# A change to a kernel

A Trainium2 kernel in raw Bass. Each change is traced through the code before it is run; then its result is given, and at the end why.

## The inputs

From the reference program:

~~~python
D_MODEL = 1024
BATCH = 1
SEQ = 256
DEPTH = 2
CTX_LEN = 256
GRID_W = 64
A_HEADS = 4
A_HD = 64
A_VD = 2 * A_HD
A_QK = A_HEADS * 2 * A_HD
A_VW = A_HEADS * A_VD
M_HEADS = 4
M_QK = 64
M_V = 128
M_QKW = M_HEADS * M_QK
M_VW = M_HEADS * M_V
G_HEADS = 4
G_HD = 128
G_W = G_HEADS * G_HD
CONV_K = 5
BRANCH_W = 512
D_FF = 4 * D_MODEL
CHUNK = 64
Q_BLOCK = 128
ROPE_BASE = 10000.0
EPS = 1e-6
IN_SPLITS = (A_QK, A_QK, A_VW,
             M_QKW, M_QKW, M_VW, M_VW, 4 * M_HEADS,
             G_W, G_W, G_W, G_W, 4 * G_HEADS,
             3 * D_MODEL)
D_IN = sum(IN_SPLITS)
kernel_name = 'hybrid_diffattn_mlstm_gdn_dit_trunk'
_drawn_inputs = setup_inputs
def setup_inputs(seed: int = 0) -> dict:
    key = jax.random.key(seed)
    ks = jax.random.split(key, 24)
    f32 = jnp.float32
    def nrm(k, shape, scale):
        return jax.random.normal(k, shape, f32) * scale
    dt = jnp.exp(jax.random.uniform(ks[15], (DEPTH, 2, G_HEADS), f32, math.log(1e-3), math.log(1e-1)))
    return {
        'x': nrm(ks[0], (BATCH, SEQ, D_MODEL), 1.0),
        'c': nrm(ks[1], (BATCH, D_MODEL), 1.0),
        'ctx': nrm(ks[2], (BATCH, CTX_LEN, D_MODEL), 1.0),
        'c_ctx': nrm(ks[3], (D_MODEL,), 1.0),
        'w_ada': nrm(ks[4], (DEPTH, D_MODEL, 6 * D_MODEL), 0.5 * D_MODEL ** -0.5),
        'b_ada': nrm(ks[5], (DEPTH, 6 * D_MODEL), 0.02),
        'norm_gains': 1.0 + nrm(ks[6], (DEPTH, 4, D_MODEL), 0.02),
        'w_in': nrm(ks[7], (DEPTH, D_MODEL, D_IN), D_MODEL ** -0.5),
        'b_in': nrm(ks[8], (DEPTH, D_IN), 0.02),
        'a_lambda': nrm(ks[9], (DEPTH, 4, A_HD), 0.1),
        'a_norm': 1.0 + nrm(ks[10], (DEPTH, A_VD), 0.02),
        'm_fbias': jnp.linspace(3.0, 6.0, M_HEADS, dtype=f32)[None, None, :] + nrm(ks[11], (DEPTH, 2, M_HEADS), 0.1),
        'm_norm': 1.0 + nrm(ks[12], (DEPTH, M_HEADS, M_V), 0.02),
        'g_conv': nrm(ks[13], (DEPTH, CONV_K, 3 * G_W), CONV_K ** -0.5),
        'g_alog': jnp.log(jax.random.uniform(ks[14], (DEPTH, 2, G_HEADS), f32, 1.0, 16.0)),
        'g_dtbias': dt + jnp.log(-jnp.expm1(-dt)),
        'g_norm': 1.0 + nrm(ks[16], (DEPTH, G_HD), 0.02),
        'w_branch': nrm(ks[17], (DEPTH, 3, BRANCH_W, D_MODEL), BRANCH_W ** -0.5),
        'w_out': nrm(ks[18], (DEPTH, D_MODEL, D_MODEL), D_MODEL ** -0.5),
        'w_ff1': nrm(ks[19], (DEPTH, D_MODEL, D_FF), D_MODEL ** -0.5),
        'w_ff2': nrm(ks[20], (DEPTH, D_FF, D_MODEL), D_FF ** -0.5),
    }
def setup_inputs(seed=0):
    import zlib
    import numpy as np
    out = dict(_drawn_inputs(seed))
    spreads = {}
    factors = {'a_lambda': 4.987, 'a_norm': 8.0, 'm_norm': 8.0, 'g_norm': 8.0}
    for name, (base, spread) in spreads.items():
        noise = np.random.default_rng([zlib.crc32(name.encode()), seed]).standard_normal(out[name].shape)
        drawn = base * np.exp(spread * noise) if base else spread * noise
        out[name] = __import__('jax').numpy.asarray(drawn.astype(out[name].dtype))
    for name, factor in factors.items():
        out[name] = (out[name] * factor).astype(out[name].dtype)
    return out
~~~

## The kernel

This version passes the check below. Parts that the changes do not touch are left out, as marked.

~~~python
import math
from contextlib import ExitStack
import numpy as np
import concourse.bass as bass
from concourse import mybir
F32 = mybir.dt.float32
BF16 = mybir.dt.bfloat16
U8 = mybir.dt.uint8
ALU = mybir.AluOpType
ACT = mybir.ActivationFunctionType
AX_X = mybir.AxisListType.X
P = 128
DEPTH, DM, CTX, LAT = 2, 1024, 256, 256
TOK = CTX + LAT
KD = DM // P
NT = TOK // P
HEADS, A_HD, M_QK, M_V, G_HD = 4, 64, 64, 128, 128
CONV_K, D_FF, GRID_W = 5, 4096, 64
FT = D_FF // P
EPS = 1e-6
LEVELS = 7
RING = 4
CW = 2048
# ... lines 24 to 27 left out
B_ADA, R_C = 64, 112
# ... lines 29 to 34 stand in the diff
    ident = np.eye(P, dtype=np.float32)
    tri_f = (k[:, None] <= k[None, :]).astype(np.float32)
# ... lines 37 to 44 left out
    inv_freq = np.float32(10000.0) ** (-np.arange(0, half, 2, dtype=np.float32) / np.float32(half))
    tok = np.arange(LAT)
# ... lines 47 to 59 stand in the diff
        blk = k >> lv
# ... lines 61 to 63 left out
def plan():
    segs, chunks, where, gaps, beside = [], [], {}, {}, {}
    taken = {"act": 0, "dve": 0}
    def chunk(l, kind, i):
        chunks.append([l, kind, i, None])
        return len(chunks) - 1
    def seg(l, kind, i, c, engine, bank=None, evacuated=True):
        n = len(segs)
        if evacuated:
            taken[engine] += 1
        if bank is None:
            bank = len([s for s in segs if s[4] < 2 and s[1] != "ff2"]) % 2
        segs.append((l, kind, i, c, bank,
                     engine if evacuated else None, taken[engine]))
        if c is not None:
            chunks[c][3] = n
        where.setdefault((l, kind), []).append(n)
        return n
    def group(l, kind, engine, order=range(4), bank=None):
        for i in order:
            if i % 2 == 0:
# ... lines 85 to 102 stand in the diff
        count = 0
# ... lines 104 to 127 stand in the diff
                for nb in range(2):
                    bg = chunk(l, "bg", (b, 2 * half + nb))
# ... lines 130 to 133 left out
        for nb in range(4):
# ... lines 135 to 137 left out
        for n in range(16):
            c = chunk(l, "ff1", n)
            for i in range(2):
                seg(l, "ff1", 2 * n + i, c, "act")
        for nb in range(4):
# ... lines 143 to 149 stand in the diff
                 const_f, const_b, const_m, out):
    SEGS, CHUNKS, WHERE, IN_GAP, BESIDE = plan()
    def tokens(l):
        return (0, TOK) if l < DEPTH - 1 else (CTX, LAT)
    with ExitStack() as stack:
        def sb(name, shape, dt=F32):
            return stack.enter_context(nc.sbuf_tensor(name, shape, dt))
# ... lines 157 to 168 stand in the diff
        cm = sb("cm", [P, 2, LEVELS, P], U8)
        ones = sb("ones", [P, P])
        cols1 = sb("cols1", [P, DEPTH, P])
        cols2 = sb("cols2", [P, DEPTH, P])
# ... lines 173 to 177 left out
        xt = sb("xt", [P, KD, TOK])
        ht = sb("ht", [P, KD, TOK])
        ring = sb("ring", [P, RING, CW])
        arena = sb("arena", [P, 19480])
        work = sb("work", [P, 18, 512])
        def part(at, n):
            return arena[:, at:at + n]
        gq = part(0, 2048).rearrange("p (h t) -> p h t", h=4)
        gk = part(2048, 2048).rearrange("p (h t) -> p h t", h=4)
# ... lines 187 to 196 left out
        aq, ak, av = gq, gk, gk_tok
        hidden = part(0, 16384).rearrange("p (f t) -> p f t", f=FT)
        ot_of = {1: part(0, 4096).rearrange("p (k t) -> p k t", k=KD), 3: work[:, 0:8, :]}
# ... lines 200 to 206 left out
        silu_c = sb("silu_c", [P, 2, KD])
        ada = sb("ada", [P, 2, 48, 2])
        mod_scale = sb("mod_scale", [P, 2, KD, 2])
        out_gate = sb("out_gate", [P, 2, KD, 2])
# ... lines 211 to 221 left out
        gstate = sb("gstate", [P, 2, HEADS, G_HD])
        row_buf = sb("row_buf", [P, 8, P])
# ... lines 224 to 230 stand in the diff
        mstate = gstate[:, :, :, :].rearrange("p d h c -> p (d h c)")[:, 0:4 * (M_V + 1)]\
            .rearrange("p (d i c) -> p d i c", d=2, i=2)
        amax = sb("amax", [P, 2, 8])
        post_stat = sb("post_stat", [P, NT, HEADS])
        names = (
# ... lines 236 to 245 stand in the diff
            "ml_small ml_rows ml_exp ml_cols ml_ecol ml_arg ml_decay ml_qk ml_p ml_qb ml_qg ml_kw ml_num "
# ... lines 247 to 251 left out
        S = {n: sem(n) for n in names}
# ... lines 253 to 255 left out
        block = stack.enter_context(nc.Block())
# ... lines 257 to 266 left out
        def compact(a, lv):
            return a.rearrange("p (h b s) -> p h b s", h=HEADS, s=2 ** lv)
        def sofar(counts, l):
# ... lines 270 to 275 stand in the diff
            return WHERE[(l, kind)][i]
        def token_tiles(l):
            t0, n = tokens(l)
# ... lines 279 to 283 left out
        def attn_units(l):
# ... lines 285 to 290 stand in the diff
            return bank[3][:, 129 * i:129 * i + 129]
        @block.sync
        def _(sp):
            sp.dma_start(cf[:, :], const_f).then_inc(S["consts_in"], 16)
# ... lines 295 to 350 left out
        def _(pool):
            steps = [0]
            def link(ins):
                steps[0] += 1
                ins.then_inc(S["pool_step"], 1)
                pool.wait_ge(S["pool_step"], steps[0])
# ... lines 357 to 359 left out
            for l in range(DEPTH):
# ... lines 361 to 364 left out
                pool.dma_start(fdt_bias[:, l, 8:16], flat(g_dtbias[l])).then_inc(S["params_in"], 16)
# ... lines 366 to 378 stand in the diff
# ... lines 379 to 382 left out
                for j in range(8):
                    t0, n = seg_tokens(l, "gq" if j < 4 else "gk")
# ... lines 385 to 392 left out
                for p in range(4):
# ... lines 394 to 399 left out
                    for d in range(2):
                        pool.wait_ge(G[d]["neg"], g + 1)
                        keys = four(gk_tok[:, CHUNK_OF[d][p], :])
                        for tile, at in ((6, 12), (7, 4)):
# ... lines 404 to 409 stand in the diff
# ... lines 410 to 418 left out
# ... lines 419 to 424 stand in the diff
# ... lines 425 to 428 left out
                    nc.gpsimd.tensor_tensor(merged[:, cc, 0:n], merged[:, cc, 0:n], gated[j % 2][:, 0:n],
# ... lines 430 to 439 stand in the diff
            def link(ins):
                steps[0] += 1
                ins.then_inc(S["act_step"], 1)
                act.wait_ge(S["act_step"], steps[0])
# ... lines 444 to 449 stand in the diff
                    return
                act.wait_ge(S["dense_ready"], n + 1)
# ... lines 452 to 460 stand in the diff
# ... lines 461 to 478 left out
                elif kind == "bg":
# ... lines 480 to 483 left out
                    nc.scalar.activation(gate_sig[k % 2][:, 0:tn], ps[:, 0:tn], ACT.Sigmoid,
# ... lines 485 to 498 stand in the diff
            act.wait_ge(S["ones_set"], 1)
            act.wait_ge(S["masks_ready"], 1)
            for l in range(DEPTH):
                act.wait_ge(S["cols_psum"], 2 * l + 1)
                nc.scalar.copy(cols1[:, l, :], bank[2 + 2 * l][:, 0:P]).then_inc(S["cols_ready"], 1)
                act.wait_ge(S["cols_psum"], 2 * l + 2)
                nc.scalar.copy(cols2[:, l, 0:98], bank[3 + 2 * l][:, 0:98]).then_inc(S["cols_ready"], 1)
            act.wait_ge(S["cols_ready"], 4)
            nc.scalar.activation(silu_c[:, :, :].rearrange("p a k -> p (a k)"), cols1[:, 0, R_C:R_C + 16],
                                 ACT.Sigmoid).then_inc(S["csig"], 1)
            for k in range(KD):
                act.wait_ge(S["xtr_psum"], k + 1)
                nc.scalar.copy(xt[:, k, :], bank[4 + k % 4][:, :]).then_inc(S["xtr_ready"], 1)
            act.wait_ge(S["lam_sum"], 1)
            nc.scalar.activation(lam2[:, :, :], lam2[:, :, :], ACT.Exp).then_inc(S["lam_exp"], 1)
# ... lines 514 to 533 stand in the diff
            def modulate(l, which):
# ... lines 535 to 541 stand in the diff
                        cond = 1 if a < CTX else 0
                        last = nc.scalar.activation(ht[:, k, a:a + CTX], work[:, k, a - t0:a - t0 + CTX], ACT.Identity,
                                                    scale=mod_scale[:, s, k, cond:cond + 1],
                                                    bias=ada[:, l % 2, 24 * s + k, cond:cond + 1])
                    last.then_inc(S["h_ready"], 1)
            eps_col = sb("eps_col", [P, 2])
            link(nc.scalar.activation(eps_col[:, 0:1], ones[:, 0:1], ACT.Copy, scale=EPS))
            for l in range(DEPTH):
                if l == 0:
# ... lines 551 to 556 stand in the diff
                nc.scalar.activation(beta[:, :, :], gates[:, :, 24:32], ACT.Exp, scale=-1.0)
                nc.scalar.activation(egate[:, :, :], egate[:, :, :], ACT.Ln, bias=1.0).then_inc(S["gates_exp"], 1)
                def conv_sigmoid(j):
                    t0, n = seg_tokens(l, "gq" if j < 4 else "gk")
# ... lines 561 to 564 left out
                def l2_root(j):
                    t0, n = seg_tokens(l, "gq" if j < 4 else "gk")
# ... lines 567 to 569 left out
# ... lines 570 to 576 stand in the diff
# ... lines 577 to 652 left out
                for k in range(steps_a):
# ... lines 654 to 657 left out
                    for j in range(32 // steps_a // 2 * k, 32 // steps_a // 2 * (k + 1)):
                        dense(l, "bg", [j])
# ... lines 660 to 665 stand in the diff
                norm(l, 2)
# ... lines 667 to 671 left out
        def _(dve):
            steps = [0]
            def link(ins):
                steps[0] += 1
                ins.then_inc(S["dve_step"], 1)
# ... lines 677 to 682 stand in the diff
            def take(n):
# ... lines 684 to 686 left out
# ... lines 687 to 693 stand in the diff
                                                  cols1[:, l, at:at + 2].unsqueeze(2).broadcast_to((P, 2, 2)), ALU.add)
                elif kind == "gate":
                    ins = nc.vector.tensor_tensor(gates[:, :, :], ps[:, 0:128].rearrange("p (t c) -> p t c", t=NT),
# ... lines 697 to 743 left out
            nc.vector.tensor_reduce(lam2[:, :, :], lam_prod, op=ALU.add, axis=AX_X).then_inc(S["lam_sum"], 1)
# ... lines 745 to 754 left out
            def normed(l, which):
                t0, n = (0, TOK) if which == 0 else tokens(l)
                root_to_rstd(l, which)
                for k in range(KD):
                    nc.vector.tensor_tensor(work[:, k, 0:n], xt[:, k, t0:t0 + n], rstd[:, 0:n], ALU.mult)\
                        .then_inc(S["scaled_ready"], 1)
# ... lines 761 to 786 stand in the diff
                two = lambda a: a.unsqueeze(1).broadcast_to((P, NT, a.shape[1]))
# ... lines 788 to 801 left out
                nc.vector.tensor_scalar(nbeta[:, :, :], beta[:, :, :], -1.0, None, ALU.mult).then_inc(S["gates_ready"], 1)
# ... lines 803 to 844 left out
                for p in range(4):
# ... lines 846 to 885 left out
                    for lv in range(1, LEVELS):
# ... lines 887 to 889 left out
                        for d in range(2):
# ... lines 891 to 893 left out
                            if lv < LEVELS - 1:
                                dve.wait_ge(G[d]["t"], (LEVELS - 2) * g + lv)
                                nc.vector.copy_predicated(parity(slot(d, 4), lv, d), mask(1 - d, d),
                                                          compact(bank[4 * d + 3][:, 0:256], lv)).then_inc(G[d]["tout"], 1)
# ... lines 898 to 903 stand in the diff
                        t = CHUNK_OF[d][p]
                        dve.wait_ge(G[d]["v"], g + 1)
# ... lines 906 to 960 left out
                for u, (d, t) in enumerate(UNITS):
# ... lines 962 to 986 left out
                    if gives:
# ... lines 988 to 995 left out
                        nc.vector.tensor_tensor(work[:, 1, 256:512], bank[6][:, 0:256], work[:, 0, 256:512], ALU.mult)\
# ... lines 997 to 1002 stand in the diff
# ... lines 1003 to 1024 left out
                    ins.then_inc(S["ml_state"], 1)
                    if gives:
# ... lines 1027 to 1032 stand in the diff
                    dve.wait_ge(S["rope_psum"], n + 1)
                    link(nc.vector.tensor_tensor(dst, dst, cos_t, ALU.mult))
                    link(nc.vector.tensor_tensor(work[:, 4, 0:256], bank[4 + j % 2][:, 0:256], sin_t, ALU.mult))
                    nc.vector.tensor_tensor(dst, dst, work[:, 4, 0:256], ALU.add).then_inc(S["rope_out"], 1)
# ... lines 1037 to 1083 left out
        def _(pe):
# ... lines 1085 to 1093 left out
            def dense(l, kind, idx=None):
                for n in WHERE[(l, kind)] if idx is None else [WHERE[(l, kind)][k] for k in idx]:
                    segment(n)
            def segment(n, start=0, end=4):
                l, kind, i, ch, bk, engine, _ = SEGS[n]
                ps = bank[bk]
# ... lines 1100 to 1106 stand in the diff
                if kind == "ada":
                    for k in range(2 * start, 2 * end):
                        last = mm(ps[0:2, 0:256], silu_c[:, :, k], w[:, k, :], start=k == 0, stop=k == KD - 1)
                elif kind == "adat":
                    evacuated(pe, seg_of(l, "ada", i))
# ... lines 1112 to 1117 stand in the diff
# ... lines 1118 to 1127 left out
                                      start=k == 0, stop=k == KD - 1)
# ... lines 1129 to 1134 stand in the diff
                    b, cc = i
# ... lines 1136 to 1157 left out
                nc.tensor.transpose(bank[2 + 2 * l][:, 0:P], rows1[:, l, :], ident).then_inc(S["cols_psum"], 1)
                nc.tensor.transpose(bank[3 + 2 * l][:, 0:98], rows2[0:98, l, :], ident[0:98, 0:98]).then_inc(S["cols_psum"], 1)
# ... lines 1160 to 1162 left out
            for k in range(KD):
# ... lines 1164 to 1167 left out
                last.then_inc(S["xtr_psum"], 1)
            pe.wait_ge(S["xtr_ready"], KD)
            pe.wait_ge(S["masks_ready"], 1)
# ... lines 1171 to 1189 stand in the diff
                    if j >= 2:
                        pe.wait_ge(S["l2_root"], 8 * l + j - 1)
# ... lines 1192 to 1197 stand in the diff
                    dense(l, "gz", [h])
# ... lines 1199 to 1345 left out
                for u, (d, t) in enumerate(UNITS):
# ... lines 1347 to 1399 left out
# ... lines 1400 to 1405 stand in the diff
                    src = (aq if j < 4 else ak)[:, j % 4, CTX:TOK]
                    if j >= 2:
                        pe.wait_ge(S["rope_out"], 8 * l + j - 1)
                    mm(bank[4 + j % 2][:, 0:LAT], rope_r, src, start=True, stop=True).then_inc(S["rope_psum"], 1)
# ... lines 1410 to 1447 left out
# ... lines 1448 to 1461 stand in the diff
                        last = nc.tensor.transpose(bank[2 + 2 * t + hf][:, q * P:(q + 1) * P],
# ... lines 1463 to 1466 left out
def kernel(**inputs):
# ... lines 1468 to 1476 left out
    for name, a in every:
        arrays[f"in_{name}"] = a
        args.append(nc.dram_tensor(f"in_{name}", a.shape, _mybir.dt.from_np(a.dtype), kind="ExternalInput").ap())
    args.append(nc.dram_tensor("out_0", (1, LAT, DM), F32, kind="ExternalOutput").ap())
# ... lines 1481 to 1483 left out
~~~

## The check

Each version is built for the chip and then run in the instruction-level simulator with its race detector on. The run must end, and the outputs must be finite and agree with the reference within bounds. A version can fail by a data race, a semaphore race, a deadlock, NaN or inf, wrong values, a read of memory that it has not written, or a refusal by the build. The simulator fills memory that was never written with NaN and refuses most reads of bytes that still belong to an earlier tile.

## Change 1, to the kernel above

~~~diff
--- before.py
+++ after.py
@@ -29,6 +29,7 @@
 R_GAIN, R_CONV, R_AN, R_MN, R_GN = 0, 32, 92, 93, 97
 UNITS = [(0, 0), (1, 1), (0, 1), (1, 0), (0, 2), (1, 3), (0, 3), (1, 2)]
 FIRST_VISIT = {0, 1, 4, 5}
+ADA_NOW = 8
 GAPS = 2 * (LEVELS - 1)
 def shape_constants():
     k = np.arange(P)
@@ -47,13 +48,11 @@
     row, col = (tok // GRID_W).astype(np.float32), (tok % GRID_W).astype(np.float32)
     ar, ac = row[:, None] * inv_freq, col[:, None] * inv_freq
     ang = np.concatenate([ar, ar, ac, ac] * 2, axis=-1).T.astype(np.float32)
-    sel = np.zeros((P, HEADS, P), np.float32)
     selp = np.zeros((P, 2, P), np.float32)
     for h in range(HEADS):
-        sel[h, h, :] = 1.0
         selp[h, h // 2, 64 * (h % 2):64 * (h % 2) + 64] = 1.0
     f = np.concatenate([ident, tri_f, tri_b, rope, np.cos(ang), np.sin(ang),
-                        sel.reshape(P, -1), selp.reshape(P, -1)], axis=1).astype(np.float32)
+                        selp.reshape(P, -1)], axis=1).astype(np.float32)
     b = np.stack([ident, (1 - tri_f) * -1e30, (1 - tri_b) * -1e30], axis=1).astype(np.float32)
     m = np.zeros((P, 2, LEVELS, P), np.float32)
     for lv in range(LEVELS):
@@ -85,18 +84,20 @@
                 group.chunk = chunk(l, kind, i // 2)
             n = seg(l, kind, i, group.chunk, engine, bank)
         return n
-    def modulation(l, n, banks=(None, None)):
-        got = [seg(l, "ada", n, chunk(l, "ada", n), "act", banks[0])]
-        if n > 0:
-            got.append(seg(l, "adat", n - 1, None, "dve", banks[1]))
-        return got
+    def columns(block, bank=None):
+        l, n, c = block
+        return seg(l, "adam", n, c, "dve", bank)
+    block = None
     for l in range(DEPTH):
         if l == 0:
-            for n in range(24):
-                modulation(l, n)
-            seg(l, "adat", 23, None, "dve")
+            for n in range(ADA_NOW):
+                seg(l, "ada", n, chunk(l, "ada", n), "act")
+                if n > 0:
+                    seg(l, "adat", n - 1, None, "dve")
+            seg(l, "adat", ADA_NOW - 1, None, "dve")
+        group(l, "gq", "act", [0])
         seg(l, "gate", 0, None, "dve")
-        group(l, "gq", "act")
+        group(l, "gq", "act", [1, 2, 3])
         group(l, "gk", "act")
         group(l, "gv", "act")
         group(l, "gz", "dve")
@@ -104,24 +105,25 @@
         for p in range(4):
             pieces = []
             for q in range(4):
+                if block is not None:
+                    pieces.append([(columns(block, 2 + 4 * (count % 2)), 0, 4)])
+                    count += 1
+                n = ADA_NOW + 4 * p + q
+                block = (l, n, chunk(l, "ada", n))
                 if q < 3:
                     kind, i = (("mqk", "mv", "mo")[(3 * p + q) // 4], (3 * p + q) % 4)
                     n = group(l, kind, "act" if kind == "mo" else "dve", [i], 2 + 4 * (count % 2))
                     count += 1
                     pieces += [[(n, k, k + 1)] for k in range(4)]
-                if l + 1 < DEPTH:
-                    got = modulation(l + 1, 4 * p + q, (2 + 4 * (count % 2), 2 + 4 * ((count + 1) % 2)))
-                    count += len(got)
-                    pieces += [[(got[0], 0, 2)], [(got[0], 2, 4)] + [(n, 0, 4) for n in got[1:]]]
             for x in range(GAPS):
                 gaps[(l, p, x)] = sum(pieces[x * len(pieces) // GAPS:(x + 1) * len(pieces) // GAPS], [])
         for u in range(8):
-            beside[(l, u)] = [group(l, ("aq", "ak", "av")[m // 4], "dve", [m % 4])
-                              for m in range(12 * u // 8, 12 * (u + 1) // 8)]
-            if l + 1 < DEPTH:
-                beside[(l, u)] += modulation(l + 1, 16 + u)
-                if u == 7:
-                    beside[(l, u)].append(seg(l + 1, "adat", 23, None, "dve"))
+            beside[(l, u)] = [columns(block)] if block is not None else []
+            block = (l + 1, u, chunk(l + 1, "ada", u)) if l + 1 < DEPTH else None
+            beside[(l, u)] += [group(l, ("aq", "ak", "av")[m // 4], "dve", [m % 4])
+                               for m in range(12 * u // 8, 12 * (u + 1) // 8)]
+        beside[(l, 8)] = [columns(block)] if block is not None else []
+        block = None
         for b in (2, 1, 0):
             for half in range(2):
                 wb = chunk(l, "wb", (b, half))
@@ -143,7 +145,7 @@
             for kc in range(4):
                 c = chunk(l, "ff2", (nb, kc))
                 for i in range(2):
-                    seg(l, "ff2", (nb, kc, i), c, "act", bank=2 + (2 * nb + i) % 6, evacuated=kc == 3)
+                    seg(l, "ff2", (nb, kc, i), c, "act", bank=2 + (2 * nb + i) % 5, evacuated=kc == 3)
     return segs, chunks, where, gaps, beside
 def hybrid_trunk(nc, x, c, ctx, c_ctx, w_ada, b_ada, norm_gains, w_in, b_in, a_lambda, a_norm,
                  m_fbias, m_norm, g_conv, g_alog, g_dtbias, g_norm, w_branch, w_out, w_ff1, w_ff2,
@@ -157,12 +159,12 @@
         def sem(name):
             return stack.enter_context(nc.semaphore(name))
         bank = [stack.enter_context(nc.psum_tensor(f"bank{i}", [P, 512], F32)) for i in range(8)]
-        cf = sb("cf", [P, 4 * P + 2 * LAT + 6 * P])
+        cf = sb("cf", [P, 4 * P + 2 * LAT + 2 * P])
         ident, tri = cf[:, 0:P], [cf[:, P:2 * P], cf[:, 2 * P:3 * P]]
         rope_r = cf[:, 3 * P:4 * P]
         cos_t, sin_t = cf[:, 512:768], cf[:, 768:1024]
-        sel = [cf[0:4, 1024 + h * P:1024 + (h + 1) * P] for h in range(HEADS)]
-        selp = [cf[0:4, 1536 + i * P:1536 + (i + 1) * P] for i in range(2)]
+        sel = [cf[0:4, h:h + 1].broadcast_to((HEADS, P)) for h in range(HEADS)]
+        selp = [cf[0:4, 1024 + i * P:1024 + (i + 1) * P] for i in range(2)]
         cb = sb("cb", [P, 3, P], BF16)
         ident_b = cb[:, 0, :]
         mask_b = [cb[:, 1 + d, :].unsqueeze(1).broadcast_to((P, HEADS, P)) for d in range(2)]
@@ -224,7 +226,9 @@
         mrow = row_buf[0:4, :, :]
         grow = [mrow[:, 4 * d:4 * d + 3, :] for d in range(2)]
         rstd = row_buf[:, 0:4, :].rearrange("p a c -> p (a c)")
-        ada_rows = sb("ada_rows", [2, 2, 256])
+        ada_sums = sb("ada_sums", [P, 2, 2, 256])
+        ada_product = sb("ada_product", [P, 256])
+        ada_rows = ada_sums[0:2, :, 0, :]
         mmax = sb("mmax", [4, 2])
         mcol = sb("mcol", [P, 16])
         mden = sb("mden", [P, 8])
@@ -236,10 +240,10 @@
             "consts_in params_in rows_in x_in chunk_in0 chunk_in1 chunk_in2 chunk_in3 gatew_in out_stored "
             "ones_set masks_ready pads_set states_zero "
             "dense_ready taken_act taken_dve act_step dve_step pool_step "
-            "vbias_in cols_psum cols_ready csig silu_ready ada_ready "
-            "xtr_psum xtr_ready lam_sum lam_exp lam_ready "
-            "sq_ready sq_used norm_sum norm_root rstd_ready scaled_ready h_ready "
-            "gates_z gates_exp gates_ready gate_segment_done "
+            "vbias_in cols_psum cols_ready csig silu_ready ada_latents ada_context ada_ready "
+            "xtr_psum xtr_ready lam_sum lam_exp "
+            "sq_ready sq_used norm_root scaled_ready h_ready res_scaled res_odd "
+            "gates_z gates_exp gates_ready "
             "conv_done conv_sig conv_out vt_psum vt_out l2_sq l2_sum l2_root l2_out kt_psum kt_out "
             "gz_sig "
             "slots_set "
@@ -270,6 +274,17 @@
             return sum(counts[:l])
         def evacuated(eng, n):
             eng.wait_ge(S["taken_" + SEGS[n][5]], SEGS[n][6])
+        ADA_SEGS = [n for n in range(len(SEGS)) if SEGS[n][1] == "adam"]
+        def modulation_block(eng, l, n):
+            m = [SEGS[s][0::2][:2] == (l, n) for s in ADA_SEGS].index(True)
+            c = SEGS[ADA_SEGS[m]][3]
+            eng.wait_ge(S[f"chunk_in{c % RING}"], 16 * (c // RING + 1))
+            eng.wait_ge(S["dense_ready"], (ADA_SEGS[m - 2] if m >= 2 else seg_of(0, "adat", ADA_NOW - 1)) + 1)
+            return m, ring[:, c % RING, :].rearrange("p (k n) -> p k n", k=KD)
+        def last_columns(l, now):
+            if l == 0:
+                return seg_of(l, "adat") if now else seg_of(l, "adam")
+            return seg_of(l, "adam", ADA_NOW - 1 if now else -1)
         def completed(fill):
             return [n for n, _, to in fill if to == 4]
         def seg_of(l, kind, i=-1):
@@ -285,6 +300,9 @@
             return sum(4 * len(token_tiles(k)) for k in range(l))
         def norm_count(l, which):
             return 4 * l + which
+        def residual_done(eng, n):
+            eng.wait_ge(S["res_ready"], n * KD // 2)
+            eng.wait_ge(S["res_odd"], n * KD // 2)
         def scaled_count(l, which):
             return 2 * KD * l + KD * (which // 2)
         def mlstm_c(i):
@@ -366,13 +384,24 @@
                 pool.dma_start(alog[:, l, :], flat(g_alog[l])).then_inc(S["params_in"], 16)
                 pool.dma_start(lamv[:, l, :, :].rearrange("p a b -> p (a b)"), flat(a_lambda[l])).then_inc(S["params_in"], 16)
             pool.wait_ge(S["consts_in"], 16 * 3)
+            pool.wait_ge(S["silu_ready"], 1)
+            def modulation_sum(l, n):
+                m, w = modulation_block(pool, l, n)
+                acc = ada_sums[:, m % 2, 1, :]
+                link(nc.gpsimd.tensor_scalar(acc, w[:, 0, :], silu_c[:, 1, 0:1], None, ALU.mult))
+                for k in range(1, KD):
+                    link(nc.gpsimd.tensor_scalar(ada_product[:, :], w[:, k, :], silu_c[:, 1, k:k + 1], None, ALU.mult))
+                    ins = nc.gpsimd.tensor_tensor(acc, acc, ada_product[:, :], ALU.add)
+                    if k < KD - 1:
+                        link(ins)
+                ins.then_inc(S["ada_context"], 1)
             for l in range(DEPTH):
                 if l > 0:
                     evacuated(pool, seg_of(l - 1, "av"))
                 for a, at in ((0, M_VC), (1, A_V)):
                     pool.dma_start(v_bias[:, a, :], b_in[l, at:at + 512].partition_broadcast(P)).then_inc(S["vbias_in"], 16)
                 if l > 0:
-                    pool.wait_ge(S["res_ready"], 2 * l * KD)
+                    residual_done(pool, 2 * l)
                 for r in range(3):
                     for s in range(2):
                         nc.gpsimd.memset(raw[:, r, s, 0:2], 0.0)
@@ -404,6 +433,8 @@
                             nc.gpsimd.tensor_tensor(four(slot(d, tile)), keys,
                                                     gecol[d][:, at:at + 4].unsqueeze(2).broadcast_to((P, 4, P)), ALU.mult)\
                                 .then_inc(G[d]["ke"], 1)
+                    for n in range(ADA_NOW + 4 * p, ADA_NOW + 4 * p + 4):
+                        modulation_sum(l, n)
                 def post_squares(b):
                     for j, t in enumerate(token_tiles(l)):
                         n = post_count(l, b) + j
@@ -419,6 +450,9 @@
                         nc.gpsimd.tensor_tensor(work[:, 8 + j % 2, :], oacc[:, t, :], oacc[:, t, :],
                                                 ALU.mult).then_inc(S["post_sq"], 1)
                 post_squares(2)
+                if l + 1 < DEPTH:
+                    for n in range(ADA_NOW):
+                        modulation_sum(l + 1, n)
                 post_squares(1)
                 t0, n = tokens(l)
                 for j in range(16):
@@ -430,10 +464,18 @@
                                             ALU.add).then_inc(S["y_ready"], 1)
                     if cc == 7:
                         pool.wait_ge(S["y_ready"], 16 * l + j + 1)
+                def residual_odd(which):
+                    t0, n = tokens(l)
+                    for k in range(1, KD, 2):
+                        pool.wait_ge(S["res_scaled"], KD * (2 * l + which // 2) + k + 1)
+                        nc.gpsimd.tensor_tensor(xt[:, k, t0:t0 + n], xt[:, k, t0:t0 + n], ot_of[which][:, k, 0:n],
+                                                ALU.add).then_inc(S["res_odd"], 1)
+                residual_odd(1)
                 for f in range(FT):
                     evacuated(pool, seg_of(l, "ff1", f))
                     nc.gpsimd.tensor_tensor(hidden[:, f, 0:n], work[:, 8 + f % 2, 0:n], work[:, 8 + f % 2, 0:n],
                                             ALU.mult).then_inc(S["hid_ready"], 1)
+                residual_odd(3)
         @block.scalar
         def _(act):
             steps = [0]
@@ -444,6 +486,15 @@
             def dense(l, kind, idx=None):
                 for n in WHERE[(l, kind)] if idx is None else [WHERE[(l, kind)][k] for k in idx]:
                     take(n)
+            def sublayer_out(l, which, k, ps, n):
+                m = KD * norm_count(l, which) + k
+                act.wait_ge(S["sq_used"], m - 1)
+                nc.scalar.activation(work[:, 8 + k % 2, 0:n], ps[:, 0:n], ACT.Square).then_inc(S["sq_ready"], 1)
+                for a in range(0, n, CTX):
+                    cond = 1 if a + tokens(l)[0] < CTX else 0
+                    ins = nc.scalar.activation(ot_of[which][:, k, a:a + CTX], ps[:, a:a + CTX], ACT.Identity,
+                                               scale=out_gate[:, which // 2, k, cond:cond + 1])
+                ins.then_inc(S["taken_act"], 1)
             def take(n):
                 l, kind, i, _, bk, engine, o = SEGS[n]
                 if engine != "act" and kind != "gz":
@@ -452,9 +503,8 @@
                 ps = bank[bk]
                 t0, tn = seg_tokens(l, kind)
                 if kind == "ada":
-                    if 24 * l + i >= 2:
-                        k = 24 * l + i - 2
-                        act.wait_ge(S["dense_ready"], seg_of(k // 24, "adat", k % 24) + 1)
+                    if i >= 2:
+                        act.wait_ge(S["dense_ready"], seg_of(l, "adat", i - 2) + 1)
                     nc.scalar.copy(ada_rows[:, i % 2, :], ps[0:2, 0:256]).then_inc(S["taken_act"], 1)
                 elif kind in ("gq", "gk", "gv"):
                     j = {"gq": 0, "gk": 4, "gv": 8}[kind] + i
@@ -485,14 +535,16 @@
                                          bias=cols1[:, l, B_BG + 8 * b + cc:B_BG + 8 * b + cc + 1])\
                         .then_inc(S["taken_act"], 1)
                 elif kind == "wo":
-                    nc.scalar.copy(ot_of[1][:, i, 0:tn], ps[:, 0:tn]).then_inc(S["taken_act"], 1)
+                    sublayer_out(l, 1, i, ps, tn)
                 elif kind == "ff1":
                     if FT * l + i >= 2:
                         act.wait_ge(S["hid_ready"], FT * l + i - 1)
                     nc.scalar.activation(work[:, 8 + i % 2, 0:tn], ps[:, 0:tn], ACT.Relu).then_inc(S["taken_act"], 1)
                 elif kind == "ff2" and engine == "act":
                     nb, _, q = i
-                    nc.scalar.copy(ot_of[3][:, 2 * nb + q, 0:tn], ps[:, 0:tn]).then_inc(S["taken_act"], 1)
+                    if 2 * nb + q == 0:
+                        act.wait_ge(S["hid_ready"], FT * (l + 1))
+                    sublayer_out(l, 3, 2 * nb + q, ps, tn)
             def prev_gz(l, i, back):
                 k = 4 * l + i - back
                 return seg_of(k // 4, "gz", k % 4)
@@ -514,20 +566,18 @@
             def norm(l, which):
                 t0, n = (0, TOK) if which == 0 else tokens(l)
                 q = norm_count(l, which)
-                for k in range(KD):
-                    if which in (0, 2):
-                        src = xt[:, k, t0:t0 + n]
-                        if which == 0 and l == 0:
-                            act.wait_ge(S["xtr_ready"], KD)
-                        elif k == 0:
-                            act.wait_ge(S["res_ready"], KD * (2 * l + which // 2))
+                for k in range(KD) if which in (0, 2) else ():
+                    if which == 0 and l == 0:
+                        act.wait_ge(S["xtr_ready"], KD)
                     else:
-                        src = ot_of[which][:, k, 0:n]
-                        if k == 0:
-                            evacuated(act, seg_of(l, "wo" if which == 1 else "ff2"))
+                        before = 2 * l + which // 2 - 1
+                        if k % 2 == 0:
+                            act.wait_ge(S["res_ready"], before * KD // 2 + k // 2 + 1)
+                        else:
+                            act.wait_ge(S["res_odd"], before * KD // 2 + k // 2 + 1)
                     if KD * q + k >= 2:
                         act.wait_ge(S["sq_used"], KD * q + k - 1)
-                    nc.scalar.activation(work[:, 8 + k % 2, 0:n], src, ACT.Square).then_inc(S["sq_ready"], 1)
+                    nc.scalar.activation(work[:, 8 + k % 2, 0:n], xt[:, k, t0:t0 + n], ACT.Square).then_inc(S["sq_ready"], 1)
                 act.wait_ge(S["sq_used"], KD * q + KD)
                 nc.scalar.activation(rstd[:, 0:n], bank[7][:, 0:n], ACT.Sqrt, bias=eps_col[:, 0:1],
                                      scale=1.0 / DM).then_inc(S["norm_root"], 1)
@@ -535,7 +585,9 @@
                 t0, n = (0, TOK) if which == 0 else tokens(l)
                 s = which // 2
                 if which == 0:
-                    act.wait_ge(S["ada_ready"], l + 1)
+                    act.wait_ge(S["ada_ready"], 2 * l + 1)
+                else:
+                    act.wait_ge(S["ada_ready"], 2 * l + 2)
                 for k in range(KD):
                     act.wait_ge(S["scaled_ready"], scaled_count(l, which) + k + 1)
                     for a in range(t0, t0 + n, CTX):
@@ -551,6 +603,7 @@
                     dense(l, "ada")
                 norm(l, 0)
                 modulate(l, 0)
+                dense(l, "gq", [0])
                 act.wait_ge(S["gates_z"], l + 1)
                 link(nc.scalar.activation(egate[:, :, :], egate[:, :, :], ACT.Exp, scale=-1.0))
                 nc.scalar.activation(coef[:, 8:16], alog[:, l, :], ACT.Exp)
@@ -570,7 +623,8 @@
                     nc.scalar.activation(work[:, 12 + j % 2, 0:n], bank[6 + j % 2][:, 0:n], ACT.Sqrt,
                                          bias=eps_col[:, 0:1]).then_inc(S["l2_root"], 1)
                 for j in range(12):
-                    dense(l, ("gq", "gk", "gv")[j // 4], [j % 4])
+                    if j > 0:
+                        dense(l, ("gq", "gk", "gv")[j // 4], [j % 4])
                     if j >= 1:
                         conv_sigmoid(j - 1)
                     if j >= 4:
@@ -660,6 +714,7 @@
                     act.wait_ge(S["at_wt"], g + 1)
                     nc.scalar.copy(work[:, 4 * (g % 2) + 3, 0:nk], bank[4][:, 0:nk]).then_inc(S["at_wtout"], 1)
                 post_roots(0)
+                act.wait_ge(S["ada_ready"], 2 * l + 2)
                 dense(l, "bg", range(16, 24))
                 dense(l, "wo")
                 norm(l, 1)
@@ -677,6 +732,19 @@
                 dve.wait_ge(S["dve_step"], steps[0])
             four = lambda a: a.rearrange("p (h c) -> p h c", h=4)
             wide = lambda a, n=P: a.unsqueeze(2).broadcast_to((P, 4, n))
+            def modulation_sum(l, n, start=0, end=KD):
+                m, w = modulation_block(dve, l, n)
+                acc = ada_sums[:, m % 2, 0, :]
+                for k in range(start, end):
+                    if k == 0:
+                        ins = nc.vector.tensor_scalar(acc, w[:, k, :], silu_c[:, 0, k:k + 1], None, ALU.mult)
+                    else:
+                        ins = nc.vector.scalar_tensor_tensor(out=acc, in0=w[:, k, :], scalar=silu_c[:, 0, k:k + 1],
+                                                             in1=acc, op0=ALU.mult, op1=ALU.add)
+                    if k < KD - 1:
+                        link(ins)
+                    else:
+                        ins.then_inc(S["ada_latents"], 1)
             def dense(l, kind, idx=None):
                 for n in WHERE[(l, kind)] if idx is None else [WHERE[(l, kind)][k] for k in idx]:
                     take(n)
@@ -687,7 +755,7 @@
                 dve.wait_ge(S["dense_ready"], n + 1)
                 ps = bank[bk]
                 t0, tn = seg_tokens(l, kind)
-                if kind == "adat":
+                if kind in ("adat", "adam"):
                     at = B_ADA + 2 * i
                     ins = nc.vector.tensor_tensor(ada[:, l % 2, 2 * i:2 * i + 2, :],
                                                   ps[:, 0:4].rearrange("p (j a) -> p j a", a=2),
@@ -761,26 +829,27 @@
             def residual(l, which):
                 t0, n = tokens(l)
                 root_to_rstd(l, which)
+                evacuated(dve, seg_of(l, "wo" if which == 1 else "ff2"))
                 ot = ot_of[which]
+                done = KD * (2 * l + which // 2)
                 for k in range(KD):
-                    for a in range(0, n, CTX):
-                        cond = 1 if a + t0 < CTX else 0
-                        link(nc.vector.scalar_tensor_tensor(out=ot[:, k, a:a + CTX], in0=ot[:, k, a:a + CTX],
-                                                            scalar=out_gate[:, which // 2, k, cond:cond + 1],
-                                                            in1=rstd[:, a:a + CTX], op0=ALU.mult, op1=ALU.mult))
-                    nc.vector.tensor_tensor(xt[:, k, t0:t0 + n], xt[:, k, t0:t0 + n], ot[:, k, 0:n], ALU.add)\
-                        .then_inc(S["res_ready"], 1)
-                dve.wait_ge(S["res_ready"], KD * (2 * l + which // 2 + 1))
+                    nc.vector.tensor_tensor(ot[:, k, 0:n], ot[:, k, 0:n], rstd[:, 0:n], ALU.mult).then_inc(S["res_scaled"], 1)
+                    if k % 2 == 1:
+                        dve.wait_ge(S["res_scaled"], done + k)
+                        nc.vector.tensor_tensor(xt[:, k - 1, t0:t0 + n], xt[:, k - 1, t0:t0 + n], ot[:, k - 1, 0:n], ALU.add)\
+                            .then_inc(S["res_ready"], 1)
+                residual_done(dve, 2 * l + which // 2 + 1)
             for l in range(DEPTH):
+                def gain(k):
+                    return cols2[:, l, R_GAIN + 8 * k:R_GAIN + 8 * k + 8].unsqueeze(2).broadcast_to((P, KD, 2))
+                def scale_columns(s):
+                    link(nc.vector.tensor_scalar(mod_scale[:, s, :, :], ada[:, l % 2, 24 * s + 8:24 * s + 16, :], 1.0, None,
+                                                 ALU.add))
+                    return nc.vector.tensor_tensor(mod_scale[:, s, :, :], mod_scale[:, s, :, :], gain(2 * s), ALU.mult)
                 if l == 0:
                     dense(l, "adat")
-                evacuated(dve, seg_of(l, "adat"))
-                for s in range(2):
-                    gain = lambda r: cols2[:, l, R_GAIN + 8 * r:R_GAIN + 8 * r + 8].unsqueeze(2).broadcast_to((P, KD, 2))
-                    link(nc.vector.tensor_scalar(mod_scale[:, s, :, :], ada[:, l % 2, 24 * s + 8:24 * s + 16, :], 1.0, None, ALU.add))
-                    link(nc.vector.tensor_tensor(mod_scale[:, s, :, :], mod_scale[:, s, :, :], gain(2 * s), ALU.mult))
-                    ins = nc.vector.tensor_tensor(out_gate[:, s, :, :], ada[:, l % 2, 24 * s + 16:24 * s + 24, :], gain(2 * s + 1), ALU.mult)
-                ins.then_inc(S["ada_ready"], 1)
+                evacuated(dve, last_columns(l, True))
+                scale_columns(0).then_inc(S["ada_ready"], 1)
                 normed(l, 0)
                 dense(l, "gate")
                 evacuated(dve, seg_of(l, "gate"))
@@ -898,6 +967,8 @@
                             dve.wait_ge(G[d]["u"], k)
                             nc.vector.copy_predicated(parity(slot(d, 3), lv, 1 - d), mask(d, 1 - d),
                                                       compact(bank[4 * d + 1][:, 0:256], lv)).then_inc(G[d]["uout"], 1)
+                        for z in range(4 * (lv - 1), 4 * lv, 2):
+                            modulation_sum(l, ADA_NOW + 4 * p + z // 6, 4 * (z % 6) // 3, 4 * (z % 6 + 2) // 3)
                         for n in completed(IN_GAP[(l, p, 2 * lv - 1)]):
                             take(n)
                     for d in range(2):
@@ -997,6 +1068,8 @@
                             .then_inc(S["ml_p"], 1)
                     for n in BESIDE[(l, u)]:
                         take(n)
+                    if l + 1 < DEPTH:
+                        modulation_sum(l + 1, u)
                     if gives:
                         dve.wait_ge(S["ml_num"], o)
                         num = [bank[4 + 2 * i][:, 0:258].rearrange("p (h c) -> p h c", h=2) for i in range(2)]
@@ -1027,6 +1100,13 @@
                         dve.wait_ge(S["ml_h"], 2 * o)
                     dve.wait_ge(S["ml_state"], g + 1)
                 post(1)
+                evacuated(dve, last_columns(l, False))
+                for s in range(2):
+                    link(nc.vector.tensor_tensor(out_gate[:, s, :, :], ada[:, l % 2, 24 * s + 16:24 * s + 24, :],
+                                                 gain(2 * s + 1), ALU.mult))
+                scale_columns(1).then_inc(S["ada_ready"], 1)
+                for n in BESIDE[(l, 8)]:
+                    take(n)
                 for j in range(8):
                     dst = (aq if j < 4 else ak)[:, j % 4, CTX:TOK]
                     n = 8 * l + j
@@ -1100,7 +1180,7 @@
                 t0, tn = seg_tokens(l, kind)
                 if start == 0:
                     bank_free(n)
-                if ch is not None:
+                if ch is not None and kind != "adam":
                     chunk_arrived(ch)
                     k_of = 4 if kind == "by" else 8
                     w = ring[:, ch % RING, :].rearrange("p (k n) -> p k n", k=k_of)
@@ -1112,6 +1192,14 @@
                     for q in range(2):
                         last = mm(ps[:, 2 * q:2 * q + 2], ada_rows[:, i % 2, q * P:(q + 1) * P], ident[0:2, 0:2],
                                   start=True, stop=True)
+                elif kind == "adam":
+                    m = sum(SEGS[k][1] == "adam" for k in range(n))
+                    pe.wait_ge(S["ada_latents"], m + 1)
+                    pe.wait_ge(S["ada_context"], m + 1)
+                    for q in range(2):
+                        for a in range(2):
+                            last = mm(ps[:, 2 * q + a:2 * q + a + 1], ada_sums[:, m % 2, a, q * P:(q + 1) * P], ones[:, 0:1],
+                                      start=True, stop=True)
                 elif kind == "gate":
                     pe.wait_ge(S["gatew_in"], 32 * (l + 1))
                     for t in range(NT):
@@ -1129,6 +1217,8 @@
                 elif kind in ("gq", "gk", "gv", "gz", "mqk", "mo", "aq", "ak", "bg", "ff1"):
                     q = (i[1] if kind == "bg" else i) % 2
                     for k in range(2 * start, 2 * end):
+                        if i == 0 and kind in ("gq", "ff1"):
+                            pe.wait_ge(S["h_ready"], 2 * KD * l + (KD if kind == "ff1" else 0) + k + 1)
                         last = mm(ps[:, 0:tn], w[:, k, q * P:(q + 1) * P], ht[:, k, t0:t0 + tn],
                                   start=k == 0, stop=k == KD - 1)
                 elif kind == "by":
@@ -1171,19 +1261,19 @@
             pe.wait_ge(S["silu_ready"], 1)
             pe.wait_ge(S["ones_set"], 1)
             def norm(l, which):
-                t0, n = (0, TOK) if which == 0 else tokens(l)
-                q = norm_count(l, which)
                 for k in range(KD):
-                    pe.wait_ge(S["sq_ready"], KD * q + k + 1)
-                    mm(bank[7][:, 0:n], ones[:, :], work[:, 8 + k % 2, 0:n], start=k == 0, stop=k == KD - 1)\
-                        .then_inc(S["sq_used"], 1)
+                    norm_sum(l, which, k)
+            def norm_sum(l, which, k):
+                n = TOK if which == 0 else tokens(l)[1]
+                m = KD * norm_count(l, which) + k
+                pe.wait_ge(S["sq_ready"], m + 1)
+                mm(bank[7][:, 0:n], ones[:, :], work[:, 8 + k % 2, 0:n], start=k == 0, stop=k == KD - 1)\
+                    .then_inc(S["sq_used"], 1)
             for l in range(DEPTH):
                 if l == 0:
-                    for n in range(WHERE[(0, "gate")][0]):
+                    for n in range(WHERE[(0, "gq")][0]):
                         segment(n)
                 norm(l, 0)
-                pe.wait_ge(S["h_ready"], 2 * KD * l + KD)
-                dense(l, "gate")
                 def l2_sum(j):
                     n = seg_tokens(l, "gq" if j < 4 else "gk")[1]
                     pe.wait_ge(S["l2_sq"], 8 * l + j + 1)
@@ -1192,6 +1282,8 @@
                     mm(bank[6 + j % 2][:, 0:n], ones[:, :], work[:, 10 + j % 2, 0:n], start=True, stop=True).then_inc(S["l2_sum"], 1)
                 for j in range(12):
                     dense(l, ("gq", "gk", "gv")[j // 4], [j % 4])
+                    if j == 0:
+                        dense(l, "gate")
                     if 3 <= j < 11:
                         l2_sum(j - 3)
                 for h in range(4):
@@ -1400,6 +1492,8 @@
                     if gives:
                         pe.wait_ge(S["ml_h"], 2 * o)
                 post(1)
+                for n in BESIDE[(l, 8)]:
+                    segment(n)
                 evacuated(pe, seg_of(l, "ak"))
                 evacuated(pe, seg_of(l, "av"))
                 for j in range(8):
@@ -1448,14 +1542,20 @@
                 for j in range(16, 24):
                     dense(l, "bg", [j])
                     dense(l, "by", [j])
-                dense(l, "wo")
-                norm(l, 1)
+                for k in range(KD):
+                    dense(l, "wo", [k])
+                    if k > 0:
+                        norm_sum(l, 1, k - 1)
+                norm_sum(l, 1, KD - 1)
                 norm(l, 2)
-                pe.wait_ge(S["h_ready"], 2 * KD * l + 2 * KD)
                 dense(l, "ff1")
-                dense(l, "ff2")
-                norm(l, 3)
-            pe.wait_ge(S["res_ready"], 2 * DEPTH * KD)
+                for n in range(32):
+                    dense(l, "ff2", [n])
+                    if n >= 8 and n % 8 < 2:
+                        norm_sum(l, 3, 2 * (n // 8 - 1) + n % 8)
+                norm_sum(l, 3, KD - 2)
+                norm_sum(l, 3, KD - 1)
+            residual_done(pe, 2 * DEPTH)
             for t in range(2):
                 for hf in range(2):
                     for q in range(4):
~~~

### Trace

1. Inventory, in diff order.
- `ADA_NOW = 8`; `sel` leaves the constants, so `cf` is 1280 floats and `sel` becomes a broadcast identity column.
- `plan()`: layer 0 keeps 8 `ada`/`adat` blocks; other blocks become `adam` segments (no PE weight read). `gq` 0 goes before `gate`. ff2 banks become `2 + … % 5`.
- Buffers: `ada_sums`, `ada_product`; `ada_rows` aliases `ada_sums[0:2, :, 0, :]`.
- Semaphores: `ada_latents`, `ada_context`, `res_scaled`, `res_odd` added; `norm_sum`, `rstd_ready`, `lam_ready`, `gate_segment_done` dropped.
- Pool: `modulation_sum`, `residual_odd`. ACT: `sublayer_out`, changed norm waits. DVE: `modulation_sum`, new `residual`, split `ada_ready`. PE: `adam`, per-k `h_ready`, interleaved `norm_sum`.

2. Constants. 512 (ident, two tri, rope) + 512 (cos, sin) + 256 (`selp`) = 1280 = `4 * P + 2 * LAT + 2 * P`. `selp` starts at 1024, as sliced. `cf[0:4, h:h+1]` holds 1 in row h and 0 in the other three, so the broadcast equals the old `sel[h]`. Its matmul uses are left out.

3. Space: +4096 and +1024 bytes, −2048 (`ada_rows`), −2048 (`cf`): net +1024 per partition. Several allocations are left out, so no total can be formed.

4. Does PE order match segment order? Layer 0 runs 0 up to `WHERE[(0, "gq")][0]`, then norm, `gq` 0, `gate`, `gq` 1. The plan lists the same. The gate's removed `h_ready` wait is replaced: `gq` 0 waits for `2*KD*l + k + 1` for k = 0..7 first. For ff1, `+KD` and segment 0 cover all eight slices.

5. `adam` arithmetic. Pool and DVE form per-partition sums over k with `silu_c[:, 1, k]` and `silu_c[:, 0, k]`. PE contracts with `ones[:, 0:1]` into `ps[:, 2*q + a]`; a = 0 is latents, matching cond 0. Each column has its own start and nothing accumulates, so the bank-wide bit clear the Trainium skill states for `first_mm` is harmless. All operands sit in SBUF at partition 0; pool touches no PSUM.

6. `ada_sums` reuse. m = 0 and 1 wait for `adat` 7, the last reader of the `ada_rows` alias. m = 2 waits for dense_ready of segment m−2. `SEGS[s][0::2][:2]` is (l, i), so the lookup is right. The order is m 0..15 for layer 0 blocks 8..23, 16..23 for layer 1 blocks 0..7, then layer 1 blocks 8..23.

7. Ring release. PE skips `chunk_arrived` for `adam` but waits for both sums, `m + 1`; dense_ready therefore follows both readers, and the loader's release by `chunks[c][3]` is sound if its unseen line uses that field.

8. Can the gaps deadlock? z runs 0,2,…,22; ranges of k are 0–2, 2–5, 5–8. DVE ends block 0 at lv 2, 1 at lv 3, 2 at lv 5, 3 at lv 6. With p = 0 there are 15 pieces: columns 0 at index 4 falls in gap 3 (lv 2, second), columns 1 at index 9 in gap 7, columns 2 at 14 in gap 11. With p ≥ 1, 16 pieces: indices 0, 5, 10, 15 fall in gaps 0, 4, 8, 11. Every one is at or after the DVE point. Gap 3 and gap 11 need a look: DVE finishes its sums and only then takes gap 2lv−1. PE's place for an odd gap is left out; the DVE order (`u` first, take after) agrees with a gap after `u`.

9. Chunks over p. Counting from A0: A0 0, mqk0 1, A1 2, A2 3, mqk2 4, A3 5, A4 6, A5 7, mv0 8, A6 9, A7 10. A7 needs A4's columns (gap 4), and DVE wants A7 at lv 5. A11 (16) needs chunk 12, whose `mv3` ends by gap 7; wanted at lv 5. Block 3's m−2 is in gap 8 at the latest, before DVE's lv 5 sums. No cycle.

10. Beside. At u, columns of u−1 come first; DVE sums u after the takes. Chunks 22 (A'0) to 35: A'2 needs A'0's columns at u = 1; A'7 (34) needs ak2, finished by ak3 at u = 5. Block 7 goes in `BESIDE[(l, 8)]`, run on PE after `post(1)`. Pool sums n = 0..7 before `post_squares(1)`; n = 7 needs n = 5's columns at u = 6, before `post(1)`. Closed.

11. `ada_product` between blocks: the last add (k = 7) is not linked, and the next block rewrites the buffer at k = 1. Is that a race? The next block's k = 0 multiply is linked. The Trainium skill's GPSIMD reference says each core serves its own 16 partitions and starts N+1 once its share of N is done, so the linked k = 0 completion on all cores follows the add. The same partitions are used by each.

12. Modulation use. 8 blocks × 2 = columns 0..15: shift and scale of s = 0, which `scale_columns(0)` and the bias need. Columns 16..47 feed `out_gate`, scale and shift of s = 1, after `last_columns(l, False)`; ACT waits for `2*l + 2` before `wo` and `modulate(l, 2)`. Layer 1 start waits for adam index 7, taken in `BESIDE[(0, 8)]`. Old-layer readers finished before the residual that precedes each rewrite.

13. `sublayer_out`. m−1 frees `work[:, 8 + k % 2]`. For `wo`, PE runs wo k then sum k−1; ACT evacuates k after sum k−2, so no cycle. For ff2, sums 0,1 follow n = 8,9, then 16,17, 24,25 and the last two at the end; output pairs finish at n = 6,7, 14,15 and so on. Bank 7 accumulates during this; the ff2 banks 2,3,4,5,6,2,3,4 avoid it, so that conflict is excluded. Does Square overwrite `work` rows 8, 9 that pool still reads? `hid_ready >= FT * (l + 1)` at ff2's first output closes it.

14. Residual. `evacuated` on the last `wo`/ff2 orders ACT's writes of `ot` and the out_gate scaling. At k = 1 DVE waits for done+1, so slice 0 is scaled; at k = 7, done+7 covers slice 6. Pool's odd k waits for k+1. Four increments go to each of `res_ready` and `res_odd` per residual. Norm's `before` = 2l for which 2 and 1 for layer 1 which 0: right. `rstd` is rewritten only after all xt slices, hence after all eight scalings.

15. Pool's new `silu_ready` wait precedes the layer loop. The params DMAs are issued before it; `masks_ready`'s setter is left out. The dropped names have no printed use.

16. Weighing: no fault follows from the printed lines. The riskiest new access is the two-engine read of a ring chunk and reuse of `ada_sums`, closed by PE's waits `ada_latents`/`ada_context >= m + 1` together with `modulation_block`'s m−2 wait. Residual doubt is the odd-gap placement on PE and the SBUF total. The forecast is a pass.

Verdict before the run: it passes the check (chance of passing: 77 in 100).

### Result

The version passed the check.

## Why change 1 passed

A near version deadlocked:

~~~text
DeadlockException: Deadlock detected!
simulate(): machine quiescent with 28 timeline(s) still parked — deadlock:
  core 0 I-118: parked on SemWait { wait: SyncWait { sync_type: semaphore, id: 114, ant_name: Some("dense_ready"), wait_mode: sem_ge_imm, wait_value: Some(35), wait_reg: None }, receive_overhead_ns: 0 }
  core 0 I-2445: parked on SemWait { wait: SyncWait { sync_type: semaphore, id: 209, ant_name: Some("gd_m_forward"), wait_mode: sem_ge_imm, wait_value: Some(3), wait_reg: None }, receive_overhead_ns: 8 }
[cut]
~~~

From that version to this one:

~~~diff
--- before.py
+++ after.py
@@ -968,8 +968,8 @@
                             nc.vector.copy_predicated(parity(slot(d, 3), lv, 1 - d), mask(d, 1 - d),
                                                       compact(bank[4 * d + 1][:, 0:256], lv)).then_inc(G[d]["uout"], 1)
+                        for z in range(4 * (lv - 1), 4 * lv, 2):
+                            modulation_sum(l, ADA_NOW + 4 * p + z // 6, 4 * (z % 6) // 3, 4 * (z % 6 + 2) // 3)
                         for n in completed(IN_GAP[(l, p, 2 * lv - 1)]):
                             take(n)
-                        for z in range(4 * (lv - 1), 4 * lv, 2):
-                            modulation_sum(l, ADA_NOW + 4 * p + z // 6, 4 * (z % 6) // 3, 4 * (z % 6 + 2) // 3)
                     for d in range(2):
                         t = CHUNK_OF[d][p]
~~~

The tight place is the first `adam` segment. With `p` = 0 there are 15 pieces; its `columns` piece is index 4, and gap 3 holds indices 3 and 4. DVE takes gap 3 at `lv` = 2. Its sum for block 8 runs k 0–2 and 2–5 at `lv` = 1, and 5–8 (`z` = 4) only at `lv` = 2. PE cannot finish that segment before `pe.wait_ge(S["ada_latents"], m + 1)` passes. So DVE must issue `modulation_sum` before `take(n)`; the `for z` loop placed above the `completed(IN_GAP[...])` loop does so.

The near version put the loop below. DVE then waited for a segment that needed the sum DVE had not yet issued: a cycle. The message fits. Layer 0 has 16 `ada`/`adat` segments, then `gq` 0, `gate`, three `gq`, four `gk`, four `gv`, four `gz`, then `mqk` 0 as 33 and the first `adam` as 34, so its wait is `dense_ready` 35. I-118's engine is not named: DVE's `take` waits for 35, Pool's block with m = 2 waits for the same 35, and so would the chunk loader, whose lines are left out, if it frees the ring slot by `chunks[c][3]`. The `gd_m_forward` wait is likely a follower. The rule comes from the code: an engine must issue its own producer before waiting for that producer's consumer.

On a chip. No chip run of this version is shown, and a pass in the simulator leaves that open.

The trace in hindsight. The forecast was right. Step 8 decided it: it put block 0's end at `lv` 2, its columns in gap 3, and noted that DVE finishes its sums and only then takes. Recomputing gives the same. Step 8 rested on left-out lines for PE's place of an odd gap, step 7 on the loader's release, step 9 on where DVE takes even gaps, step 3 on the missing allocations. The pass settles the SBUF total and, for this run, the order of gaps and chunks.

To carry over. When an engine both produces part of a segment's operand and later waits for that segment, work out for each loop trip whether the last producing instruction is issued before the wait, especially where both fall in the same trip.
